# A change to a kernel

A Trainium2 kernel in raw Bass. Each change is traced through the code before it is run; then its result is given, and at the end why.

## The inputs

From the reference program:

~~~python
D_MODEL = 1024
BATCH = 1
SEQ = 256
DEPTH = 1
HG_HEADS = 8
HG_KEY_DIM = 128
HG_VAL_DIM = D_MODEL // HG_HEADS
HG_KEY = HG_HEADS * HG_KEY_DIM
HG_VAL = HG_HEADS * HG_VAL_DIM
HG_CHUNK = 64
SG_GROUPS = 8
SG_GROUP_DIM = 64
SG_WIDTH = SG_GROUPS * SG_GROUP_DIM
SG_CHUNK = 128
FFN_HIDDEN = ((8 * D_MODEL // 3 + 255) // 256) * 256
PLE_DIM = 256
EPS = 1e-6
IN_SPLITS = (HG_KEY, HG_KEY, HG_KEY, HG_VAL, HG_VAL, SG_WIDTH, SG_WIDTH, D_MODEL, D_MODEL)
N_IN = HG_KEY * 3 + HG_VAL * 2 + SG_WIDTH * 2 + D_MODEL * 2
DEPTH_2 = 2
N_MIXERS = 2
FOURIER_GROUPS = 4
FOURIER_GROUP_DIM = D_MODEL // FOURIER_GROUPS
RET_HEADS = 4
RET_QK_DIM = D_MODEL // RET_HEADS
RET_V_DIM = 2 * RET_QK_DIM
RET_CHUNK = 128
ROPE_BASE = 10000.0
D_FF = -(-8 * D_MODEL // (3 * 256)) * 256
_drawn_inputs = setup_inputs
def setup_inputs(seed=0):
    out = dict(first_inputs(seed))
    for name, value in second_inputs(seed + 1).items():
        if name != "x":
            out[name + "_2"] = value
    return out
def setup_inputs(seed=0):
    import zlib
    import numpy as np
    out = dict(_drawn_inputs(seed))
    spreads = {}
    factors = {'sg_b': 2.684,
     'sg_ln_b': 5.742,
     'b_ada_2': 6.359,
     'norm_mix_g_2': 8.0,
     'norm_ffn_g_2': 8.0,
     'final_norm_g_2': 2.824,
     'b_ada_final_2': 4.281}
    for name, (base, spread) in spreads.items():
        noise = np.random.default_rng([zlib.crc32(name.encode()), seed]).standard_normal(out[name].shape)
        drawn = base * np.exp(spread * noise) if base else spread * noise
        out[name] = __import__('jax').numpy.asarray(drawn.astype(out[name].dtype))
    for name, factor in factors.items():
        out[name] = (out[name] * factor).astype(out[name].dtype)
    return out
~~~

## The kernel

This version passes the check below. Parts that the changes do not touch are left out, as marked.

~~~python
from contextlib import ExitStack
import concourse.bass as bass
from concourse import mybir
F32 = mybir.dt.float32
F32R = mybir.dt.float32r
U8 = mybir.dt.uint8
ALU = mybir.AluOpType
# ... lines 8 to 15 stand in the diff
KT = D // P
FF = 2816
HALF = 130
FGROUPS = 4
ROW = 288
FT = FF // P
HEADS = 8
HH = HEADS // 2
RH = 4
RV = 512
EPS = 1e-6
LAST = ((0, 512), (512, 768), (768, 1024))
TINY = 1.1754943508222875e-38
WARM = 10
RAW = 3
WS = 4
GROUPS = FT // 2
STAGES = [("zu", 2), ("zv", 2), ("qa", 2), ("fa", 2), ("ba", 2), ("zi", 4), ("zg", 4),
          ("qb", 2), ("fb", 2), ("bb", 2), ("ga", 4), ("gb", 4), ("wb", 2), ("wa", 4),
          ("wout", 4), ("ple", 1), ("ffn0", 2 * GROUPS), ("down0", GROUPS), ("pleg", 4),
          ("fo", 4), ("ffn1", 2 * GROUPS), ("down1", GROUPS), ("rva", 4), ("rq", 4), ("rk", 4), ("rvb", 4),
          ("rg", 8), ("ro", 8), ("ffn2", 2 * GROUPS), ("down2", GROUPS)]
W0 = {}
NW = 0
for _name, _n in STAGES:
    W0[_name] = NW
    NW += _n
FIRST = 2
ADA_FIRST = 1
BANKS = 4
NADA = 56
def ffn_adas(name):
    return [W0[name] + 2 * j - 1 for j in range(ADA_FIRST, GROUPS)]
ADA_TICKS = [6, 8, 18, 20, 31, 33, 37]
ADA_TICKS += ffn_adas("ffn0") + [W0["down0"] + j for j in (1, 3, 5)]
ADA_TICKS += ffn_adas("ffn1") + [W0["down1"] + j for j in (1, 3)]
ADA_TICKS += [W0["rva"] + 1, W0["rva"] + 3, W0["rq"] + 1, W0["rq"] + 3, W0["rk"], W0["rvb"], W0["rvb"] + 2]
ADA_TICKS += [W0["rg"] + 5, W0["rg"] + 7] + [W0["ro"] + j for j in range(3)]
ADA_TICKS += ffn_adas("ffn2") + [W0["down2"] + j for j in (2, 4)]
assert len(ADA_TICKS) == NADA
ADA_AT = {w: a for a, w in enumerate(ADA_TICKS)}
LATE_ADA = W0["wa"] + 3
ADA_STATIC = {w: a for w, a in ADA_AT.items()
              if w != LATE_ADA and not any(w in ffn_adas(f) for f in ("ffn0", "ffn1", "ffn2"))}
def stream_order():
    order = [("w", w) for w in range(WS)]
    for w in range(NW):
        if w + WS < NW:
            order.append(("w", w + WS))
        if w in ADA_AT:
            order.append(("a", ADA_AT[w]))
    return order
ORDER = stream_order()
AT_RAW = {c: n for n, c in enumerate(ORDER)}
NRAW = len(ORDER)
COLS = {}
NCOL = 0
for _name, _n in [("mix_pre", 8), ("ffn_pre", 8), ("mix_g", 16), ("ffn_g", 16), ("fin_g", 8),
                  ("c", 8), ("gamma", 16), ("sg_b", 8), ("b_ada", 112)]:
    COLS[_name] = NCOL
    NCOL += _n
def plan_psum():
    use, u = {}, 0
    for name, n in [("zu", 1), ("zv", 1), ("qa", 1), ("fa", 1), ("ba", 1), ("zi", 2), ("zg", 2),
                    ("qb", 1), ("fb", 1), ("bb", 1), ("ga", 2), ("gb", 2), ("wb", 2), ("wa", 2),
                    ("wout", 2), ("ffn0", GROUPS), ("down0", 2), ("pleg", 2),
                    ("fo", 2), ("ffn1", GROUPS), ("down1", 2), ("rva", 2), ("rq", 2), ("rk", 2), ("rvb", 2),
                    ("rg", 4), ("ro", 2), ("ffn2", GROUPS), ("down2", 2)]:
        use[name] = u
        u += n
    jobs, release, split, counts, splits, k = {}, [], {}, {}, 0, 0
    table = [("norm0", 4, "split"), ("rstd", 1, "rows_read"), ("sgu", 2, "sgu_read"), ("pa", 16, "p_copied"),
             ("offa", 2, "off_copied"), ("pva", 2, "pv_read"), ("tb", 2, "split"), ("pb", 16, "p_copied"),
             ("offb", 2, "off_copied"), ("pvb", 2, "pv_read"), ("ta", 4, "split"),
             ("tm", 4, "split"), ("norm1", 2, "norm"), ("ple", 4, "ple_read"), ("norm1b", 2, "norm"),
             ("h0", GROUPS, "split"), ("tx", 4, "split"),
             ("norm2", 2, "norm"), ("dft1", 4, "split"),
             ("norm2b", 2, "norm"), ("rows0", 2, "row_copied"), ("dft1b", 4, "split"),
             ("nyq", 1, "top_read"),
             ("norm3", 4, "norm"), ("h1", GROUPS, "split"), ("rows1", 2, "row_copied"),
# ... lines 96 to 114 left out
def tile_job(name, t, half=0):
# ... lines 116 to 131 left out
def program(nc, stream, x, pT, cols, rows, sg_wT, masks, ident, dft, rot, decay, out):
    with ExitStack() as ctx:
# ... lines 134 to 231 left out
        tp_done = sem("tp_done")
# ... lines 233 to 270 left out
        near_spread = sem("near_spread")
# ... lines 272 to 378 left out
        def _(pe):
# ... lines 380 to 618 left out
            def levels(half, name):
                job = JOB["pa" if half == 0 else "pb"]
                for lv in range(8):
# ... lines 622 to 625 left out
                    for s in range(2):
                        k = job + 2 * lv + s
                        claim(k)
                        for hd in range(HH):
                            if lv >= NEAR_LEVELS:
# ... lines 631 to 633 left out
                            for j in range(P // NEAR):
                                a = s * P + j * NEAR
                                mm = pe.matmul(tp[k % BANKS][j * NEAR:(j + 1) * NEAR, hd * NEAR:(hd + 1) * NEAR],
                                               sk[:, hd, a:a + NEAR], sq[:, hd, a:a + NEAR], start=True, stop=True)
# ... lines 638 to 651 left out
                pe.wait_ge(sem("p_copied"), 16 * half + 16)
                pe.wait_ge(sem("off_copied"), 2 * half + 2)
# ... lines 654 to 912 left out
                                       (GROUPS - 2, 0): lambda: gate_rows("rows5", 6)}, last=True)
        @block.scalar
        def _(act):
            sc = nc.scalar
            act.dma_start(idn[:], ident).then_inc(idn_in, 16)
            def split_hi(w):
                if w >= NW:
                    return
                n = AT_RAW["w", w]
                wait_landed(act, n)
                if w >= WS:
                    at_least(act, w_used, w - WS + 1)
                sc.activation(w_hi[:, w % WS, :], raw[:, n % RAW, :], ACT.Copy).then_inc(hi_done, 1)
            def tick(w):
                split_hi(w + WS)
            def pair_ready(w):
                at_least(act, w_used, w + 1)
            def evacuate(dst, use, func, scale=1.0, last=True):
                ins = sc.activation(dst, pair[use % 2][:], func, scale=scale)
                if last:
                    ins.then_inc(evac[use % 2], 1)
            def hi(k, dst, src=None):
                if src is None:
                    at_least(act, tp_done, k + 1)
                    src = tp[k % BANKS][:]
                sc.activation(dst, src, ACT.Copy).then_inc(t_hi, 1)
            def norm_squares(q, t, n_x):
                act.wait_ge(x_ready, n_x) if n_x else act.wait_ge(x_in[t], 16)
                sc.activation(xn[:, t, :], xres[:, t, :], ACT.Square, accum_out=st[:, q, 0, 0:1]).then_inc(ss_done, 1)
            def norm_scaled(name, t, scale, shift, dst, half=1):
                k = tile_job(name, t, half)
                act.wait_ge(tp_done, k + 1)
                if k in SPLIT:
                    at_least(act, lo_done, SPLIT[k] - 1)
                for m in range(4):
                    f = 4 * half + m
                    ins = sc.activation(dst[:, m * P:(m + 1) * P], tp[k % BANKS][:, m * P:(m + 1) * P], ACT.Identity,
                                        scale=scale[:, f:f + 1], bias=0.0 if shift is None else shift[:, f:f + 1])
                ins.then_inc(sem(RELEASE[k][0]), 1)
            def norm_hi(name, t, half):
                k = tile_job(name, t, half)
                act.wait_ge(sem(RELEASE[k][0]), RELEASE[k][1])
                hi(k, ht[0][:, 4 * half:4 * half + 4, t * P:(t + 1) * P],
                   hb[:, k % 2, :].rearrange("p (k s) -> p k s", k=4))
            def norm_his(name, t, scale, shift=None, early=False):
                if not early:
                    norm_hi(name, t, 0)
                norm_scaled(name, t, scale, shift, hb[:, (tile_job(name, t) + 1) % 2, :])
                if early:
                    norm_hi(name, t, 0)
                norm_hi(name, t, 1)
            def post_squares(q, t, w, use, halves):
                if t == 0:
                    act.wait_ge(half_ready, halves)
                else:
                    pair_ready(w)
                sc.activation(xn[:, t, :].rearrange("p (a b) -> p a b", a=2), pair[(use + t) % 2][:], ACT.Square,
                              accum_out=st[:, q, 0, 0:1]).then_inc(ss_done, 1)
            def turned(k, dst, q, t):
                hi(k, dst[0][:, 4 * q:4 * q + 4, t * P:(t + 1) * P], _four(tp[k % BANKS][:], k))
            def turned_tile(name, dst, t):
                for q in range(2):
                    turned(JOB[name] + 2 * t + q, dst, q, t)
            def _four(a, k):
                act.wait_ge(tp_done, k + 1)
                return a.rearrange("p (k s) -> p k s", k=4)
            def stage_level(half, lv):
                if lv == 0:
                    if half:
                        act.wait_ge(tp_done, JOB["pa"] + 16)
                    act.wait_ge(evac[USE["qa" if half == 0 else "qb"] % 2], USE["qa" if half == 0 else "qb"] // 2 + 1)
                    sc.activation(sq[:], qf[:], ACT.Copy).then_inc(hg_staged, 1)
                    return
                h = 1 << (lv - 1)
                v = [a[:].rearrange("p a (b two h) -> p (a b) two h", two=2, h=h) for a in (qf, qb, kf, kb, sq, sk)]
                act.wait_ge(hg_qupd, 8 * half + lv)
                at_least(act, hg_kupd, 7 * half + lv - 1)
                act.wait_ge(tp_done, JOB["pa" if half == 0 else "pb"] + 2 * lv)
                sc.activation(v[4][:, :, 1, :], v[0][:, :, 1, :], ACT.Copy)
                sc.activation(v[4][:, :, 0, :], v[1][:, :, 0, :], ACT.Copy)
                sc.activation(v[5][:, :, 0, :], v[2][:, :, 0, :], ACT.Copy)
                sc.activation(v[5][:, :, 1, :], v[3][:, :, 1, :], ACT.Copy).then_inc(hg_staged, 1)
            def across(half):
                for s in range(2):
                    k = JOB["offa" if half == 0 else "offb"] + s
                    act.wait_ge(tp_done, k + 1)
                    if half:
                        act.wait_ge(tp_done, JOB["pva"] + 2)
                    sc.activation(at[:, s, :, (1 - s) * P:(2 - s) * P], tp[k % BANKS][:].rearrange("p (a b) -> p a b", a=HH),
                                  ACT.Copy).then_inc(sem("off_copied"), 1)
            def spread_near(half):
                act.wait_ge(sem("p_copied"), 16 * half + 2 * NEAR_LEVELS)
                for s in range(2):
                    for j in range(P // NEAR):
                        rows = slice(j * NEAR, (j + 1) * NEAR)
                        ins = sc.activation(at[rows, s, :, s * P + j * NEAR:s * P + (j + 1) * NEAR],
                                            at[rows, s, :, (1 - s) * P:(1 - s) * P + NEAR], ACT.Copy)
                    ins.then_inc(near_spread, 1)
            def value_squares(half):
                for t in range(TT):
                    k = JOB["pva" if half == 0 else "pvb"] + t
                    act.wait_ge(tp_done, k + 1)
                    if half:
                        act.wait_ge(a_out, 2)
                    sc.activation(osq[:, t, :], tp[k % BANKS][:], ACT.Square).then_inc(pv_sq, 1)
            def hidden_his(jobs, j):
                k = JOB[jobs] + j
                hi(k, gt[0][:, 2 * j:2 * j + 2, :], _two(tp[k % BANKS][:], k))
            def ffn(name, jobs):
                w, use = W0[name], USE[name]
                for j in range(GROUPS):
                    pair_ready(w + 2 * j + 1)
                    if j >= 4:
                        act.wait_ge(tp_done, JOB[jobs] + j - 3)
                    sc.activation(prod(j), pair[(use + j) % 2][:, :, 0:256], ACT.Silu).then_inc(silu_done, 1)
                    if j and j % 2 == 0:
                        hidden_his(jobs, j - 2)
                        hidden_his(jobs, j - 1)
                    tick(w + 2 * j)
                    tick(w + 2 * j + 1)
            def _two(a, k):
                act.wait_ge(tp_done, k + 1)
                return a.rearrange("p (a b) -> p a b", a=2)
            def gate_rows(name, row):
                for half in range(2):
                    k = JOB[name] + half
                    act.wait_ge(tp_done, k + 1)
                    sc.activation(row[:, half * 512:(half + 1) * 512], tp[k % BANKS][:], ACT.Copy).then_inc(sem("row_copied"), 1)
            def hi_piece(w, q):
                act.wait_ge((first_in, next_in)[w][q], 16)
                sc.activation(w_hi[:, w, q * 512:(q + 1) * 512], raw[:, w, q * 512:(q + 1) * 512],
                              ACT.Copy).then_inc(hi_done, 1)
            def scaled_hi(t, half):
                k = tile_job("norm0", t, half)
                act.wait_ge(tp_done, k + 1)
                for m in range(4):
                    f = 4 * half + m
                    ins = sc.activation(hx[0][:, f, t * P:(t + 1) * P], tp[k % BANKS][:, m * P:(m + 1) * P], ACT.Identity,
                                        scale=mix_pre(f), bias=0.0)
                    if k == JOB["norm0"] and m < 3:
                        ins.then_inc(first_hi, 1)
                ins.then_inc(t_hi, 1)
            def scaled_gelu(dst, use):
                act.wait_ge(rstd_done, RQ["norm0"] + 2)
                for t in range(TT):
                    ins = sc.activation(dst[:, t, :], pair[use % 2][:, t, :], ACT.Gelu, scale=st[:, RQ["norm0"] + t, 2, 0:1])
                ins.then_inc(evac[use % 2], 1)
            norm_squares(RQ["norm0"], 0, 0)
            act.wait_ge(idn_in, 16)
            scaled_hi(0, 0)
            for q in range(PIECES):
                hi_piece(0, q)
            scaled_hi(1, 0)
            hi_piece(1, 0)
            scaled_hi(0, 1)
            for q in range(1, PIECES):
                hi_piece(1, q)
            scaled_hi(1, 1)
            act.wait_ge(col_in, 16)
            split_hi(2)
            norm_squares(RQ["norm0"] + 1, 1, 0)
            split_hi(3)
            tick(0)
            act.wait_ge(lb_e, 1)
            sc.activation(lbt[:, 1, :], lbt[:, 0, :], ACT.Exp).then_inc(lb_e, 1)
            act.wait_ge(sem("rows_read"), 1)
# ... lines 1079 to 1126 left out
            def gated_chunks(half, name0, plan):
                for lv in range(8):
# ... lines 1129 to 1137 left out
                    if lv == NEAR_LEVELS - 1:
# ... lines 1139 to 1320 left out
        def _(dve):
# ... lines 1322 to 1524 left out
            def take_scores(half, lv):
                for s in range(2):
# ... lines 1527 to 1530 left out
                        dve.wait_ge(sem("p_copied"), n - 2)
                    if lv < NEAR_LEVELS:
                        v.copy_predicated(at[:, s, :, (1 - s) * P:(1 - s) * P + NEAR],
                                          msk[:, lv:lv + 1, 0:NEAR].to_broadcast([P, HH, NEAR]),
                                          tp[k % BANKS][:, 0:HH * NEAR].rearrange("p (a b) -> p a b", a=HH)
                                          ).then_inc(sem("p_copied"), 1)
                        continue
                    if lv == NEAR_LEVELS:
                        dve.wait_ge(near_spread, 2 * half + s + 1)
                    v.copy_predicated(at[:, s, :, s * P:(s + 1) * P], msk[:, lv:lv + 1, :].to_broadcast([P, HH, P]),
                                      tp[k % BANKS][:].rearrange("p (a b) -> p a b", a=HH)).then_inc(sem("p_copied"), 1)
# ... lines 1542 to 1643 left out
            for j in range(P // NEAR):
                rows = slice(j * NEAR, (j + 1) * NEAR)
                link(v.tensor_copy(msk[rows, 0:NEAR_LEVELS, 0:NEAR], mskf[rows, 0:NEAR_LEVELS, rows]))
            link(v.tensor_copy(msk[:, NEAR_LEVELS:, :], mskf[:, NEAR_LEVELS:, :]))
# ... lines 1648 to 2034 left out
    for half, h in enumerate("ab"):
# ... lines 2036 to 2084 left out
~~~

## The check

Each version is built for the chip and then run in the instruction-level simulator with its race detector on. The run must end, and the outputs must be finite and agree with the reference within bounds. A version can fail by a data race, a semaphore race, a deadlock, NaN or inf, wrong values, a read of memory that it has not written, or a refusal by the build. The simulator fills memory that was never written with NaN and refuses most reads of bytes that still belong to an earlier tile.

## Change 1, to the kernel above

~~~diff
--- before.py
+++ after.py
@@ -8,8 +8,8 @@
 ACT = mybir.ActivationFunctionType
 AX = mybir.AxisListType
 P = 128
-NEAR = 32
-NEAR_LEVELS = 6
+NEAR = 64
+NEAR_LEVELS = 7
 S = 256
 TT = S // P
 D = 1024
~~~

### Trace

1. The diff has one hunk with two constants.
- `NEAR` 32 → 64: alters the diagonal block size in the PE score matmuls (PSUM `tp[k % BANKS]`), the staging columns of `at`, the spread copies on ScalarE, and the `msk` build.
- `NEAR_LEVELS` 6 → 7: moves level 6 to the near form, moves the place of `spread_near`, and alters the `p_copied` threshold and the `msk` split.

2. Do the levels fit the block? `h = 1 << (lv - 1)` and the views group `two h`, so level lv pairs inside blocks of 2^lv: lv 1 has 2, lv 5 has 32, lv 6 has 64, lv 7 has 128. With 64 and 7, near levels 0 to 6 stay inside 64-blocks. Only lv 7 crosses, and it keeps the full form. The two constants agree.

3. PE: `tp[k % BANKS][j * NEAR:(j + 1) * NEAR, hd * NEAR:(hd + 1) * NEAR]`, with j in 0..1 and hd in 0..3. Outputs are partitions 0-63 and 64-127, columns 0-63 up to 192-255, inside one 512-column bank. The operands `sk[:, hd, a:a + NEAR]` use a = 0, 64, 128, 192, ending at 256. K is 128, so no two row tiles arise, and start partitions 0 and 64 are legal. Does `start=True` harm neighbours? The Trainium skill's PSUM page says it clears bits and not data, and nothing accumulates here. Closed.

4. DVE near copy: it reads `tp[k % BANKS][:, 0:HH * NEAR]`, 256 columns by 128 partitions, all written by the 8 matmuls. It writes 64 staging columns: s=0 at 128-191, s=1 at 0-63. Both lie in the opposite half, clear of the diagonal half. Mask shape is [P, 4, 64] for all three operands.

5. Masks: j=0 copies `mskf[0:64, 0:7, 0:64]`, j=1 copies `mskf[64:128, 0:7, 64:128]` into columns 0-63. The second copy fills `msk[:, 7:, :]`. Every mask byte read by lv 0-6 (columns 0-63) and lv 7 (all) is written. There are two `link` calls fewer; the body of `link` and any wait on its count are left out.

6. Semaphores, half 0: each level adds 2 to `p_copied`, so lv 0-6 give 14. `spread_near` waits for `16 * 0 + 14`; half 1 waits for 30 = 16 + 14. It adds 2 to `near_spread`, and DVE at `lv == 7` waits for 1 then 2, in half 1 for 3 then 4. Counts agree.

7. Can it cycle? ACT reaches `spread_near` at lv 6 and needs the lv 6 scores. Those need `hg_staged` of lv 6. The call formerly stood at lv 5 with the same need one level lower. Lines 1129-1137 hold the staging order and the plan items and are left out. The printed `stage_level(7)` needs only `hg_qupd`, `hg_kupd` and `tp_done` of levels up to 6, not lv 7 copies. No cycle shows.

8. Spread: for j=1, partitions 64-127, source columns 128-191 (s=0), destination 64-127; for s=1, source 0-63, destination 192-255. No overlap of source and destination; start partition 64 is legal.

9. Does `across` overwrite staging before the spread has read it? Formerly off job pa+16 claimed the bank of pa+12, a lv 6 copy that waited on `near_spread`. Now pa+12 is a near copy and carries no such wait. What remains is ACT's own order: spread issues at lv 6, `across` later waits for `tp_done` of an off job. The spread reads and the `across` writes are on one queue that the skill calls strict FIFO, a read before a later write. The skill's warning concerns a write then a read on one engine; it does not settle this case as a hazard. DVE's staging writes precede through `p_copied` 14. This edge is thinner than before, and it stays a small risk.

10. The final lv 7 writes follow `near_spread`, and PE reads `at` after `p_copied` 16 and `off_copied` 2, so the spread results are complete.

11. Are the staging columns zero where no mask is set? The spread carries all 64 by 64 elements, and half 1 follows `across` data. No clearing line is printed. Whether a clear is limited to 32 columns by a literal, no printed line shows.

12. Weighing: geometry, masks and counts all scale with the two constants. The riskiest access is the near copy into columns 32-63 of staging and its spread, closed by `p_copied` 14 and `near_spread`. Remaining doubts are unseen clearing and the same-engine order of step 9. The forecast is a pass.

Verdict before the run: it passes the check (chance of passing: 75 in 100).

### Result

The version failed with a data race.

~~~text
RaceCondition: Single-core race (core 0)
WRITE(at_91) without proper synchronization with prior op READ(at_91) which is Activation instruction #91, but this WRITE is only synchronized with Activation instructions through #90.
Prior Instruction I-7348 : ACT Activation wait:S[p_copied]>=14 out=[dt.float32@at_91_set:[[2048, 64], [256, 4], [1, 64]]] in=[dt.float32@at_91_set+128:[[2048, 64], [256, 4], [1, 64]], 0, 1, 0] func=ActivationFunctionType.Copy 
Current Instruction I-7362 : ACT Activation wait:S[tp_done]>=24 out=[dt.float32@at_91_set+128:[[2048, 128], [256, 4], [1, 128]]] in=[dt.float32@tp3_set:[[512, 128], [1, 512]], 0, 1, 0] func=ActivationFunctionType.Copy  update:S[off_copied]++1
~~~

## Trying a fix

Step 9 found this edge and passed it on queue order. I-7348, under `p_copied` >= 14, is a `spread_near(0)` read of staging at +128. I-7362 is `across(0)` with s=0: `offa` is job 4 + 1 + 2 + 16 = 23, hence `tp_done` >= 24. `across` needs a wait for `near_spread`.

~~~diff
--- before.py
+++ after.py
@@ -996,4 +996,5 @@
                 for s in range(2):
                     k = JOB["offa" if half == 0 else "offb"] + s
+                    act.wait_ge(near_spread, 2 * half + s + 1)
                     act.wait_ge(tp_done, k + 1)
                     if half:
~~~

The wait asks for 1 and 2 in half 0 and for 3 and 4 in half 1, the counts that DVE already uses, so each `across` write follows the spread reads of its own s. ScalarE waits on its own semaphore, which is safe only if `spread_near` stands earlier in its program; the message shows that for half 0, and half 1 likely follows the same loop. A second race behind the unseen lines remains the main risk. Chance of passing: 87 in 100.

The patched version passed the check.

The run confirms that a completion wait before each `across` write closes the race, and by ending, that both `near_spread` waits can be met in half 1, which the forecast guessed from left-out lines. It was not run on a chip, and no run tested s = 1 or half 1 alone. The patch cures the fault. It orders each `across` copy only after the spreads that its count covers; no other printed place needed mending for the check to pass.

## Why change 1 failed

The message's rule decides: order on ScalarE's queue is not completion, so a wait, directly or through other engines, or an explicit drain must order the write after the last read has completed. Before the change, the level 6 copies of the same banks followed the `near_spread` wait, and `claim`, left out, likely carried that on. Now the wait stands before jobs 21 and 22, in banks 1 and 2; jobs 23 and 24 use 3 and 0. Chip harm is unclear: the Trainium skill calls ScalarE's queue strict FIFO.

The trace in hindsight. Step 9 went wrong. It found the exact pair and the lost bank edge, then closed it with "The spread reads and the `across` writes are on one queue that the skill calls strict FIFO, a read before a later write." That takes issue order for completion order, and the failed check shows that the checker does not accept it.

The printed code showed the gap: `across` had waits for `tp_done` but none for the spread, and in the printed lines `near_spread` was awaited only by DVE at `lv == NEAR_LEVELS`. "A small risk" should have been the finding.

Step 12 then named the near copy into staging as the riskiest access, though nothing printed replaced the lost edge. Step 11's doubt about a 32-column clear named no fault, and the patched version passed with the same constants. The counts in steps 2 to 6 hold on recount.

To carry over. When a threshold moves a semaphore wait to a later level, recompute which PSUM bank's reuse carried that wait onward, and check that some wait, direct or carried through other engines, or an explicit drain still orders each later overwrite after the read's completion, even when reader and writer are both on ScalarE.
